# A change to a kernel

A Trainium2 kernel in raw Bass. Each change is traced through the code before it is run; then its result is given, and at the end why.

## The inputs

From the reference program:

~~~python
D_MODEL = 1024
BATCH = 1
SEQ = 256
DEPTH = 1
GDN_HEADS = 8
GDN_HEAD_DIM = 128
GDN_WIDTH = GDN_HEADS * GDN_HEAD_DIM
SSD_HEADS = 16
SSD_HEAD_DIM = 64
SSD_WIDTH = SSD_HEADS * SSD_HEAD_DIM
SSD_GROUPS = 2
SSD_STATE = 128
BC_WIDTH = SSD_GROUPS * SSD_STATE
MIX_WIDTH = GDN_WIDTH + SSD_WIDTH
CONV_K = 7
CHUNK = 64
N_EXPERTS = 16
EXPERT_FF = 512
EC_FACTOR = 2
EPS = 1e-6
DT_MIN = 1e-3
DT_MAX = 0.1
CONV_CH = 3 * GDN_WIDTH + SSD_WIDTH + 2 * BC_WIDTH
GATE_CH = GDN_WIDTH + SSD_WIDTH
SCALAR_CH = 4 * GDN_HEADS + 2 * SSD_HEADS
PROJ_OUT = CONV_CH + GATE_CH + SCALAR_CH
F32 = jnp.float32
DEPTH_2 = 2
BLOCK = 128
NEG = -1e30
MLA_HEADS = 8
MLA_Q_RANK = 256
MLA_KV_RANK = 128
MLA_NOPE = 64
MLA_ROPE = 32
MLA_V = 64
MLA_WIDTH = MLA_HEADS * MLA_V
ROPE_THETA = 10000.0
SWA_HEADS = 8
SWA_KV_HEADS = 2
SWA_GROUP = SWA_HEADS // SWA_KV_HEADS
SWA_HEAD_DIM = 64
SWA_WINDOW = 128
SWA_WIDTH = SWA_HEADS * SWA_HEAD_DIM
SWA_KV_WIDTH = SWA_KV_HEADS * SWA_HEAD_DIM
N_BRANCH = 3
def setup_inputs(seed=0):
    out = dict(first_inputs(seed))
    for name, value in second_inputs(seed + 1).items():
        if name != "x":
            out[name + "_2"] = value
    return out
def setup_inputs(seed=0):
    import zlib
    import numpy as np
    out = dict(_drawn_inputs(seed))
    spreads = {}
    factors = {'conv_b': 3.408,
     'gdn_norm_w': 4.728,
     'ssd_D': 5.606,
     'ssd_norm_w': 3.967,
     'norm2_w': 3.921,
     'b_ada_2': 2.773,
     'g_q_2': 8.0,
     'g_kv_2': 3.103,
     'sink_2': 28.578,
     'lam_k1_2': 8.0,
     'lam_k2_2': 19.842,
     'lam_q2_2': 2.817,
     'g_sub_2': 3.165}
    for name, (base, spread) in spreads.items():
        noise = np.random.default_rng([zlib.crc32(name.encode()), seed]).standard_normal(out[name].shape)
        drawn = base * np.exp(spread * noise) if base else spread * noise
        out[name] = __import__('jax').numpy.asarray(drawn.astype(out[name].dtype))
    for name, factor in factors.items():
        out[name] = (out[name] * factor).astype(out[name].dtype)
    return out
~~~

## The kernel

This version passes the check below. Parts that the changes do not touch are left out, as marked.

~~~python
import math
from contextlib import ExitStack
import concourse.bass as bass
from concourse import mybir
import numpy as np
P = 128
F32 = mybir.dt.float32
F32R = mybir.dt.float32r
ALU = mybir.AluOpType
ACT = mybir.ActivationFunctionType
AX_X = mybir.AxisListType.X
EPS = 1e-6
T = 256
TT = T // P
D = 1024
DK = D // P
GH, GD = 8, 128
# ... lines 18 to 20 left out
CONV_CH = 3 * GH * GD + SH * SP_ + 2 * SG * P
CT = CONV_CH // P
GATE_CH = GH * GD + SH * SP_
# ... lines 24 to 32 left out
L2 = 2
HM, NOPE, ROPE, VM = 8, 64, 32, 64
QK_M = NOPE + ROPE
HS, KVS, DS = 8, 2, 64
HD, DD = 4, 64
# ... lines 38 to 41 left out
BRANCH = 512
RQ, RKV = 256, 128
BIAS_W = 3 * P
# ... lines 45 to 47 left out
RING = 5
COLW = 512
HI = 2048
# ... lines 51 to 57 left out
MODS = 3 * DK
V_GSUB = V_BADA + L2 * MODS
V_C = V_GSUB + L2
class Steps:
    def __init__(self, sem, names):
        self.sem, self.names, self.n = sem, names.split(), 0
    def at(self, name, r=0):
        return r * len(self.names) + self.names.index(name) + 1
    def one(self, name):
        due = self.names[self.n % len(self.names)]
        assert due == name, (due, name)
        self.n += 1
        return 1
# ... lines 71 to 108 left out
def stream_plan():
    plan = [("w_in", 0, 0, DK, n * COLW, COLW) for n in range((CONV_CH + GATE_CH) // COLW)]
# ... lines 111 to 119 left out
    for l in range(L2):
        for b in range(3):
            section = [("w_in_2", l, 0, DK, c0, n) for c0, n in SECTIONS[b]]
# ... lines 123 to 131 left out
SPLIT = ("w_in_2", "w_o_mla_2", "w_o_swa_2", "w_o_diff_2", "w_out_2")
SECTIONS = [[(0, 512), (512, 416)], [(928, 512), (1440, 256), (1696, 512)],
            [(2208, 512), (2720, 512), (3232, 512), (3744, 512)]]
GATES0 = 4256
def hybrid_kernel(nc, A, out, scratch):
    plan = stream_plan()
    parts_of = [(n, i, -(-k * w // HI)) for n, (name, _, _, k, _, w) in enumerate(plan) if name in SPLIT
                for i in range(-(-k * w // HI))]
    n1, n2 = (next(n for n, block in enumerate(plan) if block[0] == name) for name in ("w_gate", "w_in_2"))
    slot = [n % 2 if n < n1 else (n - n1 + 2) % RING if n < n2 else (n - n2) % (RING - 1) for n in range(len(plan))]
    ctx = ExitStack()
    with ctx:
        def sem(name):
            return ctx.enter_context(nc.semaphore(name))
        def sb(name, *dims, where=None):
            return (where or ctx).enter_context(nc.sbuf_tensor(name, [P, *dims], F32))
        def twin(name, *dims, where=None):
            with ExitStack() as first:
                a = sb(name, *dims, where=first)
            return a, (where or ctx).enter_context(nc.sbuf_tensor(name + "_r", [P, *dims], F32R))
        bank = [ctx.enter_context(nc.psum_tensor(f"bank{i}", [P, 512], F32)) for i in range(8)]
# ... lines 153 to 158 stand in the diff
        xT, xT_r = twin("xT", DK, T)
        cols = sb("cols", 4 * P)
        eye = sb("eye", P)
        small = sb("small", 64)
        ccol = sb("ccol", DK)
        modc = sb("modc", L2 * MODS)
# ... lines 165 to 231 left out
        g_post = sb("g_post", L2, D, where=post)
        bias = sb("bias", HS + HD, BIAS_W, where=post)
        s_col = sb("s_col", L2, DK, where=post)
# ... lines 235 to 262 left out
            assert nc.sbuf_bytes_remaining > 0
        with ExitStack() as st:
# ... lines 265 to 270 stand in the diff
            oT, oT_r = twin("oT", BRANCH // P, T, where=st)
            oT_hi, xT_hi = (st.enter_context(nc.sbuf_tensor(n, [P, k, T], F32R)) for n, k in (("oT_hi", BRANCH // P), ("xT_hi", DK)))
            tmp = sb("tmp", 2, 512, where=st)
            nmx = sb("nmx", 2, 2, where=st)
            smx = sb("smx", TT, HS, where=st)
            ssum = sb("ssum", TT, HS, where=st)
# ... lines 277 to 282 stand in the diff
                cqkv = oa[:].rearrange("p t d -> p (t d)")[:, 0:TT * (RQ + RKV + ROPE)].rearrange("p (t n) -> p t n", t=TT)
                cqT = oT[:, 0:3, :]
# ... lines 285 to 300 left out
        landed = [sem(f"landed{i}") for i in range(RING)]
# ... lines 302 to 310 left out
        def parts(block):
            name, i, k0, nk, c0, n = block
# ... lines 313 to 317 left out
        def block_free(n):
            if plan[n][0] in SPLIT:
                return hi_read, max(h for h, part in enumerate(parts_of) if part[0] == n) + 1
# ... lines 321 to 331 stand in the diff
        front_pe = Steps(sem("front_pe"), "cols x0 x1 x2 x3 scal cs")
        front_act = Steps(sem("front_act"), "rms n0 n1 n2 n3 n4 n5 n6 n7 beta eg ed")
        front_dve = Steps(sem("front_dve"), "cols xn0 xn1 g gc done")
# ... lines 335 to 350 left out
        NAT = [(vnat, VT0, t, q) for t in range(TT) for q in range(2)] \
# ... lines 352 to 392 left out
        rt_act = Steps(sem("rt_act"), "rms n0 n1 n2 n3 exp affT")
        rt_dve = Steps(sem("rt_dve"), "xn max aff mask posn sel")
        rt_pe = Steps(sem("rt_pe"), "x0 x1 x2 x3 logits affT posn")
# ... lines 396 to 400 left out
        ex_act = Steps(sem("ex_act"), "silu hT y1")
        ex_dve = Steps(sem("ex_dve"), "h y0")
# ... lines 403 to 410 stand in the diff
        mp_act = Steps(sem("mp_act"), "rms c0 c1")
        mp_dve = Steps(sem("mp_dve"), "cn rope")
        mp_pe = Steps(sem("mp_pe"), "c0 c1")
        tq_pe, tq_act = Steps(sem("tq_pe"), "bank"), Steps(sem("tq_act"), "bank")
        un_s, un_T, un_V = (Steps(sem(f"un_{x}"), "unit") for x in ("s", "T", "V"))
# ... lines 416 to 418 left out
        to_act, to_dve = Steps(sem("to_act"), "t"), Steps(sem("to_dve"), "ss o")
        ot_pe, ot_act = Steps(sem("ot_pe"), "bank"), Steps(sem("ot_act"), "bank")
# ... lines 421 to 437 stand in the diff
                        [("T", 0, 128, None, [(kbT[:, 0, :], 0, 256, ACT.Copy, 1.0)]),
                         ("both", 0, 256, None, [(vb[:, t, :], 256 * t + 128, 256 * t + 256, ACT.Copy, 1.0) for t in range(TT)])],
                        [("nat", 0, 512, t, [(zb[:, t, :], 0, 512, ACT.Silu, 1.0)]) for t in range(TT)]]
# ... lines 441 to 446 stand in the diff
        pj_before = [l * (4 + 8 + 6 + 6) for l in range(L2)]
        def groups(n_b):
# ... lines 449 to 463 left out
        def _(sp):
            sp.dma_start(xres[:], A["x"][0].rearrange("(t p) d -> p t d", p=P)).then_inc(load_x, 16)
# ... lines 466 to 470 left out
            for dst, name in ((brow, "dtb"), (arow, "alog"), (drow, "ssd_D")):
                lo = 0
# ... lines 473 to 500 left out
        def _(pe):
# ... lines 502 to 513 left out
            def part_read():
                pending.append((hi_read, 1))
            part = [0]
            def take_split(name):
                n = taken[0]
                taken[0] += 1
                assert plan[n][0] == name and parts_of[part[0]][:2] == (n, 0), (plan[n], name)
                return parts_of[part[0]][2]
            def next_part():
                h = part[0]
                part[0] += 1
                pe.wait_ge(lo_done.sem, 2 * h + 2)
                _, lo, hi = part_views(h)
                return [hi, lo]
# ... lines 528 to 533 left out
            def mm3(o, a, b, start, stop):
                mm(o, a[0], b[0], start, False)
                mm(o, a[0], b[1], False, False)
                return mm(o, a[1], b[0], False, stop)
            def tr(o, i):
                return release(nc.tensor.transpose(o, i, eye[0:i.shape[0], 0:i.shape[0]]))
# ... lines 540 to 546 left out
                    pe.wait_ge(front_dve.sem, front_dve.at("xn1"))
# ... lines 548 to 647 left out
            pe.wait_ge(front_dve.sem, front_dve.at("done"))
# ... lines 649 to 651 left out
            def q4(b, i, n=1):
                return b[:, i * P:(i + n) * P]
# ... lines 654 to 830 left out
                    pe.wait_ge(rt_dve.sem, rt_dve.at("xn"))
# ... lines 832 to 835 left out
            pe.wait_ge(rt_act.sem, rt_act.at("n3"))
# ... lines 837 to 938 left out
            xs, os_ = [xT_hi[:], xT_r[:]], [oT_hi[:], oT_r[:]]
            def at(pair, *index):
                return [v[index] for v in pair]
            every = slice(None)
            def job_bank(ahead=0):
                n = pj_pe.n + ahead
# ... lines 945 to 951 stand in the diff
                        last = mm3(o[:, i * T:(i + 1) * T], at(w, every, k, slice(i * P, (i + 1) * P)), at(xs, every, k),
                                   k == 0, k == DK - 1)
                last.then_inc(pj_pe.sem, pj_pe.one("job"))
            def gate_sums(w, t, c, o):
                for k in range(DK):
                    last = mm3(o[:, c * T:(c + 1) * T], at(xs, every, k, slice(t * P, (t + 1) * P)), at(w, every, k),
# ... lines 958 to 988 stand in the diff
                                o = job_bank()
                                channel_job(next_part(), n, o)
                                part_read()
                        elif m == 1:
                            w = next_part()
                            for kind, lo, n, t, _ in section:
# ... lines 995 to 1002 left out
                                last.then_inc(pj_pe.sem, pj_pe.one("job"))
                            part_read()
                        else:
                            o = [job_bank(), job_bank(1)]
                            for c in range(m):
                                w = next_part()
                                n = section[0][2] // m
                                for t in range(TT):
                                    for k in range(DK):
                                        last = mm3(o[t][:, c * n:(c + 1) * n], at(xs, every, k, slice(t * P, (t + 1) * P)),
                                                   at(w, every, k), k == 0, k == DK - 1)
                                    if c == m - 1:
# ... lines 1015 to 1020 stand in the diff
                        last.then_inc(mp_pe.sem, mp_pe.one("c0"))
# ... lines 1022 to 1028 stand in the diff
                            for lo, n in ((0, 512), (512, 256)):
                                o = job_bank()
                                for k in range(2):
                                    last = mm(o[:, 0:n], cqT[:, k, t * P:(t + 1) * P], w[:, k, lo:lo + n], k == 0, k == 1)
                                last.then_inc(pj_pe.sem, pj_pe.one("job"))
                        block_read()
                        w = take("w_ukv_2")
                        for t in range(TT):
                            for lo in (0, 512):
                                o = job_bank()
                                mm(o[:, 0:256], cqT[:, 2, t * P:(t + 1) * P], w[:, 0, lo:lo + 256])
# ... lines 1040 to 1046 stand in the diff
                            if i >= 2:
                                pe.wait_ge(tq_act.sem, 8 * l + i - 1)
# ... lines 1049 to 1051 left out
                            last.then_inc(tq_pe.sem, tq_pe.one("bank"))
                        pe.wait_ge(tq_act.sem, 8 * l + 8)
                    pe.wait_ge(pj_act.sem, pj_pe.n)
                    if b == 1:
                        pe.wait_ge(swapped, 32 * (l + 1))
                    if n_b:
                        pe.wait_ge(bo_dve.sem, 4 * n_b)
# ... lines 1059 to 1136 left out
                        last.then_inc(ot_pe.sem, ot_pe.one("bank"))
                    if b < 2:
                        channel_job(next_part(), 2 * P, job_bank())
# ... lines 1140 to 1175 stand in the diff
            def link(ins):
                n_chain[0] += 1
                ins.then_inc(act_chain, 1)
                act.wait_ge(act_chain, n_chain[0])
            def f(o, i, fn, scale=1.0, bias=0.0, **kw):
                return nc.scalar.activation(o, i, fn, scale=scale, bias=bias, **kw)
            def split_hi(h, most=99):
                for q in range(hi_done.n, min(2 * h + 2, 2 * len(parts_of), hi_done.n + most)):
                    n = parts_of[q // 2][0]
# ... lines 1185 to 1192 stand in the diff
            act.wait_ge(load_x, 16)
            for t in range(TT):
                link(f(xn[:, t, :], xres[:, t, :], ACT.Square, accum_out=small[:, t:t + 1]))
            rms(small[:, 0:2], small[:, 2:4], D).then_inc(front_act.sem, front_act.one("rms"))
# ... lines 1197 to 1202 left out
            f(ccol[:], cols[:, V_C:V_C + DK], ACT.Silu).then_inc(c_ready, 1)
# ... lines 1204 to 1265 left out
            act.wait_ge(front_dve.sem, front_dve.at("done"))
# ... lines 1267 to 1352 left out
            rms(small[:, 0:2], small[:, 2:4], D).then_inc(rt_act.sem, rt_act.one("rms"))
# ... lines 1354 to 1373 left out
            for gi in range(NE // EG):
# ... lines 1375 to 1377 left out
                f(hid[:, gi % 2, :], bank[0][:], ACT.Silu).then_inc(ex_act.sem, ex_act.one("silu"))
                act.wait_ge(ex_pe.sem, ex_pe.at("hT", gi))
                f(hidT[:, gi % 2, :], bank[2][:], ACT.Copy).then_inc(ex_act.sem, ex_act.one("hT"))
                act.wait_ge(ex_pe.sem, ex_pe.at("y1", gi))
                f(ysb[:, gi, 512:1024], bank[5][:], ACT.Copy).then_inc(ex_act.sem, ex_act.one("y1"))
            split_hi(1)
            for t in range(TT):
                act.wait_ge(cmb_dve.sem, cmb_dve.at(f"h{t}"))
                link(f(xn2[:, t, :], xres[:, t, :], ACT.Square, accum_out=small[:, t:t + 1]))
            rms(small[:, 0:2], small[:, 2:4], D).then_inc(cmb_act.sem, cmb_act.one("rms"))
            read = [0]
            def hi_before(n):
                split_hi(read[0] + n)
# ... lines 1391 to 1423 stand in the diff
                            elif job[0] == "nat" and j == 0:
# ... lines 1425 to 1440 stand in the diff
                            v = V_GQ + 2 * l + i
                            last = f(cqT[:, i, :], bank[0][:, i * T:(i + 1) * T], ACT.Copy, scale=cols[:, v:v + 1])
                        last.then_inc(mp_act.sem, mp_act.one("c0"))
                        act.wait_ge(mp_pe.sem, mp_pe.at("c1", l))
                        f(cqT[:, 2, :], bank[1][:, 0:T], ACT.Copy, scale=cols[:, V_GKV + l:V_GKV + l + 1]
                          ).then_inc(mp_act.sem, mp_act.one("c1"))
# ... lines 1447 to 1450 left out
                        for i in range(8):
                            act.wait_ge(tq_pe.sem, 8 * l + i + 1)
                            dst = qmT if i < 4 else kmT
                            f(dst[0:QK_M, 2 * (i % 4):2 * (i % 4) + 2, :], bank[i % 2][0:QK_M, :].rearrange("p (a n) -> p a n", a=2),
                              ACT.Copy).then_inc(tq_act.sem, tq_act.one("bank"))
                        if n_b:
                            act.wait_ge(bo_dve.sem, 4 * n_b)
# ... lines 1458 to 1466 left out
                            act.wait_ge(to_dve.sem, to_dve.at("ss", r))
# ... lines 1468 to 1479 left out
                    for it in range(UNITS + 1):
                        if it < UNITS:
# ... lines 1482 to 1487 left out
                            for m in range(2):
                                src = bank[u % 2][:, m * T:(m + 1) * T] if b == 0 else prob[:, u % 2, m, :]
                                last = f(prob[:, u % 2, m, :], src, ACT.Exp, scale=SCALE_M if b == 0 else 1.0,
                                         bias=nmx[:, u % 2, m:m + 1], accum_out=ssum[:, t, 2 * i + m:2 * i + m + 1])
# ... lines 1492 to 1516 left out
                    for i in range(2):
                        act.wait_ge(ot_pe.sem, 2 * n_b + i + 1)
                        f(oT[:, 2 * i:2 * i + 2, :], bank[4 + i][:].rearrange("p (a n) -> p a n", a=2), ACT.Copy,
                          scale=g_sub[:, l:l + 1] if b == 2 else 1.0).then_inc(ot_act.sem, ot_act.one("bank"))
                    if b < 2:
                        hi_before(1)
                        do_job(proj_jobs(b + 1)[0][1])
                    hi_before(2)
# ... lines 1525 to 1543 stand in the diff
            def link(ins):
                n_chain[0] += 1
                ins.then_inc(dve_chain, 1)
                dve.wait_ge(dve_chain, n_chain[0])
            def split_lo(h, most=99):
                for q in range(lo_done.n, min(2 * h + 2, 2 * len(parts_of), lo_done.n + most)):
                    raw_, lo, hi = piece(q)
                    dve.wait_ge(hi_done.sem, q + 1)
                    tt(lo, raw_, hi.bitcast(F32), ALU.subtract).then_inc(lo_done.sem, lo_done.one("piece"))
            def split(x, hi, lo, done, step):
                link(nc.vector.tensor_copy(hi, x))
                tt(lo, x, hi.bitcast(F32), ALU.subtract).then_inc(done.sem, done.one(step))
            def inverse(v):
                link(nc.vector.reciprocal(v, v))
            tt, ts, stt = nc.vector.tensor_tensor, nc.vector.tensor_scalar, nc.vector.scalar_tensor_tensor
            nc.vector.memset(raw[:], 0.0).then_inc(margins, 1)
            nc.vector.memset(one32[:], 1.0 / 32).then_inc(c_ready, 1)
            dve.wait_ge(front_act.sem, front_act.at("rms"))
# ... lines 1562 to 1590 left out
            ts(neg_eg[:], eg[:], -1.0, None, ALU.mult).then_inc(front_dve.sem, front_dve.one("done"))
# ... lines 1592 to 1794 left out
            dve.wait_ge(rt_act.sem, rt_act.at("rms"))
# ... lines 1796 to 1798 left out
            last.then_inc(rt_dve.sem, rt_dve.one("xn"))
            nc.vector.memset(ones_t[:], 1.0)
            dve.wait_ge(rt_dve.sem, rt_dve.at("xn"))
            link(nc.vector.tensor_copy(xn2_hi[:], xn2[:]))
            dve.wait_ge(rt_pe.sem, rt_pe.at("x3"))
# ... lines 1804 to 1878 left out
            dve.wait_ge(cmb_dve.sem, cmb_dve.at("h1"))
            for t in range(TT):
                stt(out=xres[:, t, :], in0=xres[:, t, :], scalar=small[:, 2 + t:3 + t], in1=f_norm[:], op0=ALU.mult,
                    op1=ALU.mult).then_inc(cmb_dve.sem, cmb_dve.one(f"done{t}"))
            def rotate(x1, x2, shape, o1, o2):
# ... lines 1884 to 1892 left out
                tt(w[2], x2, c[0], ALU.mult)
# ... lines 1894 to 1917 stand in the diff
                                last = ts(cqkv[:, t, lo:lo + n], cqkv[:, t, lo:lo + n], stat3[:, 4 + 2 * i + t:5 + 2 * i + t], None,
# ... lines 1919 to 1923 left out
                        dve.wait_ge(pj_act.sem, jobs)
                        qv = qm.rearrange("p t (h n) -> p t h n", h=HM)
                        kv = kf.rearrange("p t (h n) -> p t h n", h=HM)
                        x1, x2 = qv[:, :, :, NOPE:NOPE + 16], qv[:, :, :, NOPE + 16:QK_M]
# ... lines 1928 to 1936 left out
                    def maxima(u):
# ... lines 1938 to 1943 left out
                        if b:
                            if g_ >= 2:
                                dve.wait_ge(un_T.sem, g_ - 1)
                            w0 = (1 - t) * P
# ... lines 1948 to 1983 left out
                                                    ).then_inc(to_dve.sem, to_dve.one("ss"))
# ... lines 1985 to 1992 left out
                            nc.vector.reciprocal(rr[:, t, :], ssum[:, t, :]).then_inc(to_dve.sem, to_dve.one("ss"))
                            dve.wait_ge(to_dve.sem, to_dve.at("ss", 2 * n_b + t))
# ... lines 1995 to 2016 left out
                              os_dve, "bank")
# ... lines 2018 to 2026 stand in the diff
                            ins = tt(v, gv, bank[i][:], ALU.mult)
# ... lines 2028 to 2030 left out
                        ins.then_inc(bo_dve.sem, bo_dve.one("q"))
                    read += 2
# ... lines 2033 to 2056 stand in the diff
            def link(ins):
                n_chain[0] += 1
                ins.then_inc(pool_chain, 1)
                pool.wait_ge(pool_chain, n_chain[0])
# ... lines 2061 to 2174 left out
~~~

## The check

Each version is built for the chip and then run in the instruction-level simulator with its race detector on. The run must end, and the outputs must be finite and agree with the reference within bounds. A version can fail by a data race, a semaphore race, a deadlock, NaN or inf, wrong values, a read of memory that it has not written, or a refusal by the build. The simulator fills memory that was never written with NaN and refuses most reads of bytes that still belong to an earlier tile.

## Change 1, to the kernel above

~~~diff
--- before.py
+++ after.py
@@ -153,6 +153,8 @@
         ring, ring_r = zip(*[twin(f"ring{i}", BLK) for i in range(RING - 1)])
         with ExitStack() as first:
             ring += (sb(f"ring{RING - 1}", BLK, where=first),)
+        with ExitStack() as first:
+            hq_r = first.enter_context(nc.sbuf_tensor("hq_r", [P, 2, HI], F32R))
         qkT = sb("qkT", 2 * HM, T)
         w_hi, w_hi_r = zip(*[twin(f"w_hi{i}", HI) for i in range(2)])
         xres = sb("xres", TT, D)
@@ -265,6 +267,8 @@
             y = sb("y", TT, D, where=st)
             xn3 = y
             z = [sb(f"z{i}", TT, BRANCH, where=st) for i in range(2)]
+            with ExitStack() as first:
+                hp_r = first.enter_context(nc.sbuf_tensor("hp_r", [P, HI], F32R))
             prob = sb("prob", 2, 2, T, where=st)
             probT = sb("probT", 2, 512, where=st)
             oa = sb("oa", TT, BRANCH, where=st)
@@ -277,6 +281,8 @@
             rr = sb("rr", TT, HS, where=st)
             krt = sb("krt", TT, ROPE, where=st)
             stat3 = sb("stat3", 16, where=st)
+            with ExitStack() as first:
+                hg_r = first.enter_context(nc.sbuf_tensor("hg_r", [P, HI], F32R))
             gs = sb("gs", TT, D, where=st)
             qm, kf = [v[:].rearrange("p t d -> p (t d)")[:, 0:TT * HM * QK_M].rearrange("p (t n) -> p t n", t=TT) for v in (y, gs)]
             with ExitStack() as s2:
@@ -321,11 +327,23 @@
             return used, sum(block[0] not in SPLIT for block in plan[:n + 1])
         hi_done, lo_done = Steps(sem("hi_done"), "piece"), Steps(sem("lo_done"), "piece")
         hi_read = sem("hi_read")
+        hi_home, home_of = [], {}
+        for h, (n, i, m) in enumerate(parts_of):
+            name, l, _, _, c0, w = plan[n]
+            if name == "w_in_2" and l and (c0, w) == SECTIONS[0][0]:
+                home = ("g", "p")[i]
+            elif name == "w_in_2" and (c0, w) == SECTIONS[0][1] or name == "w_out_2" and c0 == 0:
+                home = ("q0", "q1")[i]
+            else:
+                home = ("w0", "w1")[sum(v[0] in ("w0", "w1") for v in hi_home) % 2]
+            hi_home.append((home, home_of.get(home)))
+            home_of[home] = h
+        homes = dict(w0=w_hi_r[0][:], w1=w_hi_r[1][:], q0=hq_r[:, 0, :], q1=hq_r[:, 1, :], g=hg_r[:], p=hp_r[:])
         def part_views(h):
             n, i, m = parts_of[h]
             nk, w = plan[n][3], plan[n][5]
             return [v[slot[n]][:, 0:nk * w].rearrange("p (k n) -> p k n", k=nk)[:, :, i * w // m:(i + 1) * w // m]
-                    for v in (ring, ring_r)] + [w_hi_r[h % 2][:, 0:nk * w // m].rearrange("p (k n) -> p k n", k=nk)]
+                    for v in (ring, ring_r)] + [homes[hi_home[h][0]][:, 0:nk * w // m].rearrange("p (k n) -> p k n", k=nk)]
         def piece(q):
             return [v[:, q % 2 * v.shape[1] // 2:(q % 2 + 1) * v.shape[1] // 2] for v in part_views(q // 2)]
         act_chain, dve_chain, pool_chain = sem("act_chain"), sem("dve_chain"), sem("pool_chain")
@@ -403,8 +421,8 @@
         cmb_pe = Steps(sem("cmb_pe"), "q")
         cmb_dve = Steps(sem("cmb_dve"), "h0 h1 done0 done1")
         cmb_act = Steps(sem("cmb_act"), "rms")
-        ln_act = Steps(sem("ln_act"), "rms n0 n1 n2 n3")
-        ln_dve = Steps(sem("ln_dve"), "xn")
+        ln_act = Steps(sem("ln_act"), "rms0 n0 n1 rms1 n2 n3")
+        ln_dve = Steps(sem("ln_dve"), "xn0 xn1")
         ln_pe = Steps(sem("ln_pe"), "x0 x1 x2 x3")
         xs_dve, os_dve = Steps(sem("xs_dve"), "x0 x1 x2 x3 y0 y1 y2 y3"), Steps(sem("os_dve"), "bank")
         pj_pe, pj_act = Steps(sem("pj_pe"), "job"), Steps(sem("pj_act"), "job")
@@ -421,17 +439,16 @@
         bo_pe, bo_dve = Steps(sem("bo_pe"), "q"), Steps(sem("bo_dve"), "q")
         yt_pe, yt_act = Steps(sem("yt_pe"), "bank"), Steps(sem("yt_act"), "bank")
         w2_pe = Steps(sem("w2_pe"), "q")
-        w2_act = Steps(sem("w2_act"), "sq rms")
-        w2_dve = Steps(sem("w2_dve"), "ss x0 x1")
+        w2_act = Steps(sem("w2_act"), "rms0 rms1")
+        w2_dve = Steps(sem("w2_dve"), "x0 x1")
         swapped, x_done = sem("swapped"), sem("x_done")
         def proj_jobs(b):
             def flat(v):
                 return v.rearrange("p a n -> p (a n)")
             zb = z[b % 2]
             if b == 0:
-                return [[("nat", 0, 512, t, [(cqkv[:, t, :], 0, 416, ACT.Copy, 1.0), (zb[:, t, 0:96], 416, 512, ACT.Silu, 1.0)])
-                         for t in range(TT)],
-                        [("nat", 0, 416, t, [(zb[:, t, 96:512], 0, 416, ACT.Silu, 1.0)]) for t in range(TT)]]
+                return [[("nat", 0, 512, t, [(cqkv[:, t, :], 0, 416, ACT.Copy, 1.0), (zb[:, t, 0:96], 416, 512, ACT.Silu, 1.0)]),
+                         ("nat", 0, 416, t, [(zb[:, t, 96:512], 0, 416, ACT.Silu, 1.0)])] for t in range(TT)]
             if b == 1:
                 return [[("T", i * 256, 256, None, [(flat(qbT[:, 2 * i:2 * i + 2, :]), 0, 512, ACT.Copy, DS ** -0.5)])
                          for i in range(2)],
@@ -441,6 +458,9 @@
             return [[("T", i * 256, 256, None, [(flat(dst[:, 2 * i:2 * i + 2, :]), 0, 512, ACT.Copy, s)]) for i in range(2)]
                     for dst, s in ((qcT, DD ** -0.5), (kcT, 1.0))] + \
                    [[("nat", 0, 512, t, [(vc[:, t, :], 0, 512, ACT.Copy, 1.0)]) for t in range(TT)]]
+        def bank_of(n):
+            b, j = branch_of(n)
+            return bank[(6, 4, 7, 5)[j % 4] if b == 0 else 4 + (j + 2) % 4]
         def branch_of(n):
             n %= 12 + 6 + 6
             return (0, n) if n < 12 else (1, n - 12) if n < 18 else (2, n - 18)
@@ -945,7 +965,7 @@
                 _, j = branch_of(n)
                 if j >= 4:
                     pe.wait_ge(pj_act.sem, n - 3)
-                return bank[4 + (j + 2) % 4]
+                return bank_of(n)
             def channel_job(w, n, o):
                 for i in range(n // P):
                     for k in range(DK):
@@ -958,31 +978,54 @@
                                k == 0, k == DK - 1)
                 if c:
                     last.then_inc(gt_pe.sem, gt_pe.one("group"))
-            def gate_early(c):
-                if c == 0:
+            early = {}
+            def gate_early(c, t):
+                if (c, t) == (0, 0):
                     take_split("w_in_2")
-                w = next_part()
-                for t in range(TT):
-                    gate_sums(w, t, c, bank[2 + t])
-                part_read()
+                if t == 0:
+                    early[c] = next_part()
+                gate_sums(early[c], t, c, bank[2 + t])
+                if t:
+                    part_read()
+            def normed_transposes(l, t):
+                pe.wait_ge(ln_dve.sem, ln_dve.at(f"xn{t}", l))
+                for i in range(2):
+                    for j in range(4):
+                        k = 4 * i + j
+                        last = tr(q4(bank[2 * t + i], j), xn3[:, t, k * P:(k + 1) * P])
+                    last.then_inc(ln_pe.sem, ln_pe.one(f"x{2 * t + i}"))
+            def first_jobs(l, t, sections):
+                pe.wait_ge(xs_dve.sem, xs_dve.at(f"x{2 * t + 1}", l))
+                if l:
+                    pe.wait_ge(w2_dve.sem, w2_dve.at(f"x{t}", l - 1))
+                for ws, (kind, lo, n, _, _) in zip(sections, proj_jobs(0)[t]):
+                    o = job_bank()
+                    if t == 0:
+                        m = take_split("w_in_2")
+                    else:
+                        m = len(ws)
+                    for c in range(m):
+                        if t == 0:
+                            ws.append(next_part())
+                        for k in range(DK):
+                            last = mm3(o[:, c * n // m:(c + 1) * n // m], at(xs, every, k, slice(t * P, (t + 1) * P)), at(ws[c], every, k),
+                                       k == 0, k == DK - 1)
+                        if t:
+                            part_read()
+                    last.then_inc(pj_pe.sem, pj_pe.one("job"))
             for l in range(L2):
-                for i in range(4):
-                    if i == 0:
-                        pe.wait_ge(ln_dve.sem, l + 1)
-                    for j in range(4):
-                        k, t = 2 * i + j // 2, j % 2
-                        last = tr(q4(bank[i], j), xn3[:, t, k * P:(k + 1) * P])
-                    last.then_inc(ln_pe.sem, ln_pe.one(f"x{i}"))
+                sections = [], []
+                if l == 0:
+                    normed_transposes(0, 0)
+                first_jobs(l, 0, sections)
+                normed_transposes(l, 1)
+                first_jobs(l, 1, sections)
                 for b in range(3):
                     n_b = 3 * l + b
-                    if b == 0:
-                        pe.wait_ge(xs_dve.sem, xs_dve.at("x3", l))
-                        if l:
-                            pe.wait_ge(w2_dve.sem, w2_dve.at("x1", l - 1))
-                    else:
+                    if b:
                         pe.wait_ge(gt_act.sem, groups(n_b))
                         pe.wait_ge(ot_act.sem, 2 * n_b)
-                    for section in proj_jobs(b)[0 if b == 0 else 1:]:
+                    for section in proj_jobs(b)[1:] if b else []:
                         m = take_split("w_in_2")
                         if section[0][0] == "T" and m > 1:
                             for _, _, n, _, _ in section:
@@ -1015,6 +1058,7 @@
                                         last.then_inc(pj_pe.sem, pj_pe.one("job"))
                                 part_read()
                     if b == 0:
+                        gate_early(0, 0)
                         pe.wait_ge(mp_dve.sem, mp_dve.at("cn", l))
                         for j in range(4):
                             last = tr(q4(bank[0], j), cqkv[:, j % 2, j // 2 * P:(j // 2 + 1) * P])
@@ -1022,7 +1066,7 @@
                         for j in range(2):
                             last = tr(q4(bank[1], j), cqkv[:, j, RQ:RQ + RKV])
                         last.then_inc(mp_pe.sem, mp_pe.one("c1"))
-                        gate_early(0)
+                        gate_early(0, 1)
                         w = take("w_uq_2")
                         pe.wait_ge(mp_act.sem, mp_act.at("c1", l))
                         for t in range(TT):
@@ -1040,7 +1084,8 @@
                                 mm(o[:, 256:512], cqT[:, 2, t * P:(t + 1) * P], w[:, 0, lo + 256:lo + 512]
                                    ).then_inc(pj_pe.sem, pj_pe.one("job"))
                         block_read()
-                        gate_early(1)
+                        gate_early(1, 0)
+                        gate_early(1, 1)
                         pe.wait_ge(mp_dve.sem, mp_dve.at("rope", l))
                         for i in range(8):
                             src = qm if i < 4 else kf
@@ -1140,36 +1185,42 @@
                         part_read()
                     take_split(("w_o_mla_2", "w_o_swa_2", "w_o_diff_2")[b])
                     pe.wait_ge(os_dve.sem, 2 * n_b + 2)
+                    ws = []
                     for i in range(4):
-                        half, t = i // 2, i % 2
+                        half, t = (i % 2, i // 2) if b == 2 else (i // 2, i % 2)
                         if t == 0:
-                            w = next_part()
+                            ws.append(next_part())
                         for k in range(BRANCH // P):
-                            last = mm3(bank[i][:], at(os_, every, k, slice(t * P, (t + 1) * P)), at(w, every, k),
+                            last = mm3(bank[i][:], at(os_, every, k, slice(t * P, (t + 1) * P)), at(ws[half], every, k),
                                        k == 0, k == BRANCH // P - 1)
                         last.then_inc(bo_pe.sem, bo_pe.one("q"))
                         if t:
                             part_read()
-                for i in range(4):
-                    if i % 2 == 0:
-                        pe.wait_ge(bo_dve.sem, 12 * l + 8 + i + 2)
-                    for j in range(4):
-                        k, t = 2 * i + j // 2, j % 2
-                        last = tr(q4(bank[i], j), y[:, t, k * P:(k + 1) * P])
-                    last.then_inc(yt_pe.sem, yt_pe.one("bank"))
-                pe.wait_ge(xs_dve.sem, xs_dve.at("y3", l))
+                for t in range(TT):
+                    pe.wait_ge(bo_dve.sem, 12 * l + 8 + 2 * t + 2)
+                    for i in range(2):
+                        for j in range(4):
+                            k = 4 * i + j
+                            last = tr(q4(bank[2 * t + i], j), y[:, t, k * P:(k + 1) * P])
+                        last.then_inc(yt_pe.sem, yt_pe.one("bank"))
                 pe.wait_ge(gt_act.sem, groups_end(3 * l + 2))
-                for half in range(2):
-                    take_split("w_out_2")
-                    for c in range(2):
-                        w = next_part()
-                        for t in range(TT):
+                ws = []
+                for t in range(TT):
+                    pe.wait_ge(xs_dve.sem, xs_dve.at(f"y{2 * t + 1}", l))
+                    for half in range(2):
+                        if t == 0:
+                            take_split("w_out_2")
+                        for c in range(2):
+                            if t == 0:
+                                ws.append(next_part())
                             for k in range(DK):
                                 last = mm3(bank[4 + 2 * half + t][:, c * T:(c + 1) * T], at(xs, every, k, slice(t * P, (t + 1) * P)),
-                                           at(w, every, k), k == 0, k == DK - 1)
-                            if c:
-                                last.then_inc(w2_pe.sem, w2_pe.one("q"))
-                        part_read()
+                                           at(ws[2 * half + c], every, k), k == 0, k == DK - 1)
+                            if t:
+                                part_read()
+                        last.then_inc(w2_pe.sem, w2_pe.one("q"))
+                if l < L2 - 1:
+                    normed_transposes(l + 1, 0)
         @block.scalar
         def _(act):
             n_chain = [0]
@@ -1185,8 +1236,15 @@
                     raw_, _, hi = piece(q)
                     if q % 2 == 0:
                         act.wait_ge(landed[slot[n]], arrived(n))
-                        if q >= 4:
-                            act.wait_ge(hi_read, q // 2 - 1)
+                        home, before = hi_home[q // 2]
+                        if before is not None:
+                            act.wait_ge(hi_read, before + 1)
+                        elif home == "q0":
+                            act.wait_ge(*block_free(max(m for m in range(n2) if slot[m] == RING - 1)))
+                        if plan[n][0] == "w_out_2" and home == "q0":
+                            act.wait_ge(un_V.sem, 8 * (3 * plan[n][1] + 3))
+                        if home == "g":
+                            act.wait_ge(bo_dve.sem, 12 * plan[n][1])
                     f(hi, raw_, ACT.Copy).then_inc(hi_done.sem, hi_done.one("piece"))
             def rms(ssq, r, n):
                 return f(r, ssq, ACT.Sqrt, scale=1.0 / n, bias=EPS)
@@ -1391,33 +1449,53 @@
                 read[0] += n
             def do_job(job):
                 act.wait_ge(pj_pe.sem, pj_act.n + 1)
-                o = bank[4 + (branch_of(pj_act.n)[1] + 2) % 4]
+                o = bank_of(pj_act.n)
                 for dst, lo, hi, fn, s in job[4]:
                     last = f(dst, o[:, lo:hi], fn, scale=s)
                 last.then_inc(pj_act.sem, pj_act.one("job"))
+            def ln_squares(l, t):
+                if l == 0:
+                    act.wait_ge(cmb_dve.sem, cmb_dve.at(f"done{t}"))
+                else:
+                    act.wait_ge(w2_dve.sem, w2_dve.at(f"x{t}", l - 1))
+                link(f(xn3[:, t, :], xres[:, t, :], ACT.Square, accum_out=small[:, t:t + 1]))
+                rms(small[:, t:t + 1], small[:, 2 + t:3 + t], D).then_inc(ln_act.sem, ln_act.one(f"rms{t}"))
+            def ln_copies(l, t):
+                for i in range(2):
+                    act.wait_ge(ln_pe.sem, ln_pe.at(f"x{2 * t + i}", l))
+                    for j in range(4):
+                        k = 4 * i + j
+                        last = f(xT[:, k, t * P:(t + 1) * P], bank[2 * t + i][:, j * P:(j + 1) * P], ACT.Identity,
+                                 scale=s_col[:, l, k:k + 1], bias=modc[:, l * MODS + k:l * MODS + k + 1])
+                    last.then_inc(ln_act.sem, ln_act.one(f"n{2 * t + i}"))
+            def latent_squares(t):
+                act.wait_ge(pj_act.sem, pj_act.n)
+                for i, (lo, n) in enumerate(((0, RQ), (RQ, RKV))):
+                    last = f(tmp[:, 0, 0:n], cqkv[:, t, lo:lo + n], ACT.Square, accum_out=stat3[:, 2 * i + t:2 * i + t + 1])
+                    link(last)
+            ln_squares(0, 0)
+            ln_copies(0, 0)
+            ln_squares(0, 1)
+            ln_copies(0, 1)
             for l in range(L2):
-                for t in range(TT):
-                    if l == 0:
-                        act.wait_ge(cmb_dve.sem, cmb_dve.at(f"done{t}"))
-                    else:
-                        act.wait_ge(w2_dve.sem, w2_dve.at(f"x{t}", l - 1))
-                    link(f(xn3[:, t, :], xres[:, t, :], ACT.Square, accum_out=small[:, t:t + 1]))
-                rms(small[:, 0:2], small[:, 2:4], D).then_inc(ln_act.sem, ln_act.one("rms"))
-                for i in range(4):
-                    act.wait_ge(ln_pe.sem, ln_pe.at(f"x{i}", l))
-                    for j in range(2):
-                        k = 2 * i + j
-                        last = f(xT[:, k, :], bank[i][:, j * T:(j + 1) * T], ACT.Identity, scale=s_col[:, l, k:k + 1],
-                                 bias=modc[:, l * MODS + k:l * MODS + k + 1])
-                    last.then_inc(ln_act.sem, ln_act.one(f"n{i}"))
-                split_hi(read[0] + 1)
+                split_hi(read[0] + 3)
                 for b in range(3):
                     n_b = 3 * l + b
                     if n_b >= 2:
                         act.wait_ge(to_dve.sem, to_dve.at("o", 2 * (n_b - 2) + 1))
-                    for s_i, section in enumerate(proj_jobs(b)):
-                        if b and s_i == 0:
-                            continue
+                    if b == 0:
+                        (first, second), (third, fourth) = proj_jobs(0)
+                        do_job(first)
+                        latent_squares(0)
+                        do_job(second)
+                        do_job(third)
+                        latent_squares(1)
+                        rms(stat3[:, 0:2], stat3[:, 4:6], RQ)
+                        rms(stat3[:, 2:4], stat3[:, 6:8], RKV).then_inc(mp_act.sem, mp_act.one("rms"))
+                        do_job(fourth)
+                        read[0] += 4
+                        split_hi(read[0] + 1)
+                    for section in proj_jobs(b)[1:] if b else []:
                         for j, job in enumerate(section):
                             if job[0] == "T":
                                 hi_before(1)
@@ -1425,16 +1503,6 @@
                                 hi_before(2)
                             do_job(job)
                         split_hi(read[0] + 1)
-                        if b == 0 and s_i == 0:
-                            act.wait_ge(pj_act.sem, pj_act.n)
-                            for t in range(TT):
-                                for i, (lo, n) in enumerate(((0, RQ), (RQ, RKV))):
-                                    last = f(tmp[:, 0, 0:n], cqkv[:, t, lo:lo + n], ACT.Square,
-                                             accum_out=stat3[:, 2 * i + t:2 * i + t + 1])
-                                    link(last)
-                            link(f(stat3[:, 4:6], stat3[:, 0:2], ACT.Ln, scale=1.0 / RQ, bias=EPS))
-                            link(f(stat3[:, 6:8], stat3[:, 2:4], ACT.Ln, scale=1.0 / RKV, bias=EPS))
-                            f(stat3[:, 4:8], stat3[:, 4:8], ACT.Exp, scale=-0.5).then_inc(mp_act.sem, mp_act.one("rms"))
                     if b == 0:
                         act.wait_ge(mp_pe.sem, mp_pe.at("c0", l))
                         for i in range(2):
@@ -1525,19 +1593,27 @@
                     if b == 2:
                         split_hi(read[0] + 1)
                 for i in range(4):
+                    t, half = i // 2, i % 2
                     act.wait_ge(yt_pe.sem, 4 * l + i + 1)
-                    f(xT[:, 2 * i:2 * i + 2, :], bank[i][:].rearrange("p (a n) -> p a n", a=2), ACT.Copy
+                    f(xT_hi[:, 4 * half:4 * half + 4, t * P:(t + 1) * P], bank[i][:].rearrange("p (a n) -> p a n", a=4), ACT.Copy
                       ).then_inc(yt_act.sem, yt_act.one("bank"))
-                for i in range(4):
-                    if i % 2 == 0:
-                        hi_before(2)
-                    act.wait_ge(w2_pe.sem, 4 * l + i + 1)
-                    half, t = i // 2, i % 2
-                    last = f(tmp[:, 0, :], bank[4 + i][:], ACT.Square, accum_out=stat3[:, 8 + 2 * half + t:9 + 2 * half + t])
-                    link(last)
-                f(stat3[:, 14:16], stat3[:, 8:10], ACT.Identity, bias=0.0).then_inc(w2_act.sem, w2_act.one("sq"))
-                act.wait_ge(w2_dve.sem, w2_dve.at("ss", l))
-                rms(stat3[:, 12:14], stat3[:, 12:14], D).then_inc(w2_act.sem, w2_act.one("rms"))
+                hi_before(4)
+                for t in range(TT):
+                    for half in range(2):
+                        act.wait_ge(w2_pe.sem, 4 * l + 2 * t + half + 1)
+                        c = 8 + 2 * t
+                        link(f(oa[:, half, :], bank[4 + 2 * half + t][:], ACT.Square, accum_out=stat3[:, c + half:c + half + 1]))
+                        if half == 0:
+                            link(f(stat3[:, c:c + 1], stat3[:, c:c + 1], ACT.Identity, scale=1.0 / D, bias=EPS))
+                    f(stat3[:, 12 + t:13 + t], stat3[:, c + 1:c + 2], ACT.Sqrt, scale=1.0 / D, bias=stat3[:, c:c + 1]
+                      ).then_inc(w2_act.sem, w2_act.one(f"rms{t}"))
+                    if l < L2 - 1:
+                        if t == 0:
+                            split_hi(read[0])
+                        ln_squares(l + 1, t)
+                        if t == 0:
+                            split_hi(read[0] + 1)
+                        ln_copies(l + 1, t)
         @block.vector
         def _(dve):
             n_chain = [0]
@@ -1894,24 +1970,27 @@
                 link(tt(w[3], x1, c[1], ALU.mult))
                 tt(o1, w[0], w[1], ALU.subtract)
                 link(tt(o2, w[2], w[3], ALU.add))
+            def normed_tokens(l, t):
+                dve.wait_ge(ln_act.sem, ln_act.at(f"rms{t}", l))
+                inverse(small[:, 2 + t:3 + t])
+                ts(xn3[:, t, :], xres[:, t, :], small[:, 2 + t:3 + t], None, ALU.mult).then_inc(ln_dve.sem, ln_dve.one(f"xn{t}"))
+            def split_tokens(l, t):
+                for i in range(2):
+                    dve.wait_ge(ln_act.sem, ln_act.at(f"n{2 * t + i}", l))
+                    k, n = slice(4 * i, 4 * i + 4), slice(t * P, (t + 1) * P)
+                    split(xT[:, k, n], xT_hi[:, k, n], xT_r[:, k, n], xs_dve, f"x{2 * t + i}")
             read = 0
+            split_lo(read + 1)
+            for t in range(TT):
+                normed_tokens(0, t)
+                split_tokens(0, t)
             for l in range(L2):
-                if l == 0:
-                    split_lo(read + 1)
-                dve.wait_ge(ln_act.sem, ln_act.at("rms", l))
-                inverse(small[:, 2:4])
-                for t in range(TT):
-                    last = ts(xn3[:, t, :], xres[:, t, :], small[:, 2 + t:3 + t], None, ALU.mult)
-                last.then_inc(ln_dve.sem, ln_dve.one("xn"))
-                for i in range(4):
-                    dve.wait_ge(ln_act.sem, ln_act.at(f"n{i}", l))
-                    split(xT[:, 2 * i:2 * i + 2, :], xT_hi[:, 2 * i:2 * i + 2, :], xT_r[:, 2 * i:2 * i + 2, :], xs_dve, f"x{i}")
-                split_lo(read + 1)
+                split_lo(read + 3)
                 for b in range(3):
                     n_b = 3 * l + b
                     if b == 0:
-                        split_lo(read + 3)
                         dve.wait_ge(mp_act.sem, mp_act.at("rms", l))
+                        inverse(stat3[:, 4:8])
                         rotate(cqkv[:, :, 384:400], cqkv[:, :, 400:416], [P, TT, 16], krt[:, :, 0:16], krt[:, :, 16:32])
                         for t in range(TT):
                             for i, (lo, n) in enumerate(((0, RQ), (RQ, RKV))):
@@ -2018,9 +2097,9 @@
                     split_lo(read + 1)
                     dve.wait_ge(gt_act.sem, groups_end(n_b))
                     for i in range(4):
-                        half, t = i // 2, i % 2
+                        half, t = (i % 2, i // 2) if b == 2 else (i // 2, i % 2)
                         if i == 2:
-                            split_lo(read + 2)
+                            split_lo(read + (3 if b == 2 else 2))
                         dve.wait_ge(bo_pe.sem, 4 * n_b + i + 1)
                         v, gv = y[:, t, half * 512:(half + 1) * 512], gs[:, t, half * 512:(half + 1) * 512]
                         if b == 0:
@@ -2033,24 +2112,32 @@
                     if b < 2:
                         split_lo(read + 1)
                 for i in range(4):
+                    t, half = i // 2, i % 2
                     dve.wait_ge(yt_act.sem, 4 * l + i + 1)
-                    split(xT[:, 2 * i:2 * i + 2, :], xT_hi[:, 2 * i:2 * i + 2, :], xT_r[:, 2 * i:2 * i + 2, :], xs_dve, f"y{i}")
-                split_lo(read + 4)
+                    k, n = slice(4 * half, 4 * half + 4), slice(t * P, (t + 1) * P)
+                    tt(xT_r[:, k, n], bank[i][:].rearrange("p (a n) -> p a n", a=4), xT_hi[:, k, n].bitcast(F32), ALU.subtract
+                       ).then_inc(xs_dve.sem, xs_dve.one(f"y{i}"))
+                split_lo(read + 3)
                 read += 4
-                dve.wait_ge(w2_act.sem, w2_act.at("sq", l))
-                tt(stat3[:, 12:14], stat3[:, 8:10], stat3[:, 10:12], ALU.add).then_inc(w2_dve.sem, w2_dve.one("ss"))
-                dve.wait_ge(w2_act.sem, w2_act.at("rms", l))
-                inverse(stat3[:, 12:14])
-                for i in range(4):
-                    t, half = i // 2, i % 2
-                    cols_ = slice(half * 512, (half + 1) * 512)
-                    link(stt(out=tmp[:, i % 2, :], in0=bank[4 + 2 * half + t][:], scalar=stat3[:, 12 + t:13 + t], in1=g_post[:, l, cols_],
-                             op0=ALU.mult, op1=ALU.mult))
-                    last = tt(xres[:, t, cols_], xres[:, t, cols_], tmp[:, i % 2, :], ALU.add)
-                    if l == L2 - 1:
-                        last.then_inc(x_done, 1)
-                    elif half:
-                        last.then_inc(w2_dve.sem, w2_dve.one(f"x{t}"))
+                for t in range(TT):
+                    dve.wait_ge(w2_act.sem, w2_act.at(f"rms{t}", l))
+                    inverse(stat3[:, 12 + t:13 + t])
+                    for half in range(2):
+                        cols_ = slice(half * 512, (half + 1) * 512)
+                        link(stt(out=tmp[:, half, :], in0=bank[4 + 2 * half + t][:], scalar=stat3[:, 12 + t:13 + t],
+                                 in1=g_post[:, l, cols_], op0=ALU.mult, op1=ALU.mult))
+                        last = tt(xres[:, t, cols_], xres[:, t, cols_], tmp[:, half, :], ALU.add)
+                        if l == L2 - 1:
+                            last.then_inc(x_done, 1)
+                        elif half:
+                            last.then_inc(w2_dve.sem, w2_dve.one(f"x{t}"))
+                    if l < L2 - 1:
+                        if t == 0:
+                            split_lo(read)
+                        normed_tokens(l + 1, t)
+                        if t == 0:
+                            split_lo(read + 1)
+                        split_tokens(l + 1, t)
         @block.gpsimd
         def _(pool):
             n_chain = [0]
~~~

### Trace

1. The diff in order.
 - `hq_r`, `hp_r` and `hg_r` are new F32R overlays of freed space, with `hi_home` and `homes` choosing where each high part lives.
 - `ln_act` becomes `rms0 n0 n1 rms1 n2 n3`, and `ln_dve` becomes `xn0 xn1`. `w2_act` and `w2_dve` are renamed.
 - `proj_jobs(0)` is regrouped by token tile, and `bank_of` gives banks 6, 4, 7, 5 for branch 0.
 - PE: `gate_early(c, t)`, `normed_transposes`, `first_jobs`, the output projection reordered by token for b == 2, per-token transposes of y, `w_out_2` per token, and the next layer's first transposes.
 - ACT: new waits in `split_hi`, plus `ln_squares`, `ln_copies`, `latent_squares`, and a Square into `oa`.
 - DVE: `normed_tokens`, `split_tokens`, new `split_lo` targets, and direct reads of PSUM for the y parts.

2. Overlays. `hq_r` is 2 * 2048 * 4 = 16384 bytes, placed where `ring4` was opened and freed. `qkT` is 16 * 256 * 4 = 16384 bytes and takes the same place. `hp_r` is 8192 bytes over `prob` (4096) and `probT` (4096). `hg_r` is 8192 bytes over `gs` (2 * 1024 * 4). Each is freed at once, so the allocated total does not grow. Sizes match.

3. Step names. ACT's layer 0 calls are `ln_squares(0,0)`, `ln_copies(0,0)`, `ln_squares(0,1)`, `ln_copies(0,1)`. They give rms0, n0, n1, rms1, n2, n3, which is the new order of `ln_act`. PE gives x0, x1 and then x2, x3. DVE gives xn0, x0, x1, then xn1, x2, x3. No `one` assertion fails here.

4. Does `ln_squares(0,0)` disturb the statistics of the other token? It starts after `done0` and writes `small[:, 0:1]` and `small[:, 2:3]`. The `done1` instruction reads `small[:, 3:4]`. The bytes are disjoint, so this closes.

5. Parts. `parts_of` uses ceil(k*w/2048). Section (0,512) gives 4096/2048 = 2 parts, h = 0, 1. Section (512,416) gives ceil(3328/2048) = 2 parts, h = 2, 3. Each part has two pieces, so `next_part` for h waits `lo_done` >= 2h+2: 2, 4, 6, 8.

6. What does PE need before x2 in layer 0? Its order is `normed_transposes(0, 0)`, `first_jobs(l, 0, sections)`, `normed_transposes(l, 1)`. In `first_jobs` at t = 0, `zip(sections, proj_jobs(0)[t])` has two entries, widths 512 and 416, because `proj_jobs(0)[0]` now holds both jobs of token tile 0. Each entry takes m = 2 and calls `next_part()` twice. So PE waits `lo_done` >= 2, 4, 6 and 8 before any x2 transpose.

7. What has ACT split by then? The printed call before the combine norms is `split_hi(1)`, whose limit is min(4, ...), so `hi_done` reaches 4 (h = 0, 1). The next call is `split_hi(read[0] + 3)`, first in the layer loop. It stands after `ln_copies(0, 1)`. That copy waits `ln_pe.at("x2", 0)` = 3.

8. And DVE? It runs `split_lo(read + 1)`, up to piece 3, giving `lo_done` = 4. It then runs `normed_tokens(0,0)`, `split_tokens(0,0)`, `normed_tokens(0,1)`, `split_tokens(0,1)`, and only then `split_lo(read + 3)`. `split_tokens(0,1)` waits `ln_act.at("n2", 0)` = 5.

9. Stepping the three queues:
 - ACT posts rms0 (`ln_act` 1), DVE posts xn0, PE posts x0 and x1 (`ln_pe` 2), ACT posts n0 and n1 (3), DVE posts `xs_dve` 2.
 - PE enters `first_jobs(0,0)`: the wait for `xs_dve` >= 2 passes, h = 0 passes at `lo_done` 2, h = 1 passes at 4, and the first job goes to bank 6. For h = 2 it needs 6 and `lo_done` is 4.
 - ACT does `ln_squares(0,1)` (`ln_act` 4), then stands at `ln_pe` >= 3 while the value is 2.
 - DVE does xn1 (`ln_dve` 2), then stands at `ln_act` >= 5 while the value is 4.
 - PE needs piece 4 from DVE, DVE needs n2 from ACT, and ACT needs x2 from PE. That is a closed cycle.

10. Could an unprinted, unchanged line have split parts 2 and 3 sooner? In the old code part 2 reused `w_hi_r[0]`, and `split_hi` waited `hi_read` >= q//2 - 1 = 1 at q = 4. The first `part_read` for a part comes from PE's layer 0 jobs, after the normed transposes. An early call with target above 1 would have hung the passing version, since ACT had not yet issued the norms that those jobs need. So the left-out lines cannot bring `hi_done` above 4 at this point, and `split_lo` pieces wait for `hi_done` in turn. Extra homes in `homes` permit an earlier split of h = 2, 3, but no call asks for it.

11. Does another engine break the cycle? The only increments of `lo_done`, `ln_act` and `ln_pe` in the printed code are those of DVE, ACT and PE above. The Trainium skill's overview says each engine has its own instruction stream, synchronised only through semaphores. A wait at the head of a stream therefore keeps its later split from issuing.

12. Layer 1 has the same form. ACT calls `split_hi(read[0] + 1)` and then `ln_copies(1,0)` and `ln_copies(1,1)`, with read + 3 only afterwards. PE wants four parts in `first_jobs(1,0)` before x2. Layer 0 stops first.

13. Remaining places, briefly. w2 for t = 0 uses banks 4 and 6, and `first_jobs(1,0)` uses 6 and 4 after waiting `w2_dve` x0. w2 for t = 1 uses 5 and 7, and the later jobs wait x1. `split_tokens(1,0)` writes tokens 0:128 of `xT_hi` after w2 for t = 1 has read tokens 128:256, since PE issues `normed_transposes(l + 1, 0)` behind w2. The y split `tt` reads one PSUM input, which is legal on VectorE. None of these comes before the stop.

14. Weighing: the cycle in step 9 depends on no timing, because every wait in it is short by fixed counts, and it comes early in the second block. The accesses before it (banks 0, 1 and 6, `small`, `xn3`) show no fault in the printed lines. The forecast is a hang in layer 0, with PE at `lo_done` >= 6, ACT at `ln_pe` >= 3 and DVE at `ln_act` >= 5.

Verdict before the run: it deadlocks (chance of passing: 4 in 100).

### Result

The version deadlocked.

~~~text
DeadlockException: Deadlock detected!
simulate(): machine quiescent with 60 timeline(s) still parked — deadlock:
  core 0 I-11156: parked on SemWait { wait: SyncWait { sync_type: semaphore, id: 208, ant_name: Some("pj_act"), wait_mode: sem_ge_imm, wait_value: Some(15), wait_reg: None }, receive_overhead_ns: 8 }
  core 0 I-2519: parked on SemWait { wait: SyncWait { sync_type: semaphore, id: 112, ant_name: Some("lo_done"), wait_mode: sem_ge_imm, wait_value: Some(6), wait_reg: None }, receive_overhead_ns: 29 }
~~~

## Trying a fix

Steps 6 to 9 found this. The message's `lo_done` wait of 6 is PE's wait for part 2 before x2. The `pj_act` wait of 15 counts later jobs and is likely only downstream. Step 12's layer 1 cycle needs the same cure.

~~~diff
--- before.py
+++ after.py
@@ -1477,4 +1477,5 @@
             ln_copies(0, 0)
             ln_squares(0, 1)
+            split_hi(read[0] + 3)
             ln_copies(0, 1)
             for l in range(L2):
@@ -1612,6 +1613,5 @@
                             split_hi(read[0])
                         ln_squares(l + 1, t)
-                        if t == 0:
-                            split_hi(read[0] + 1)
+                        split_hi(read[0] + (3 if t else 1))
                         ln_copies(l + 1, t)
         @block.vector
@@ -1984,4 +1984,6 @@
             for t in range(TT):
                 normed_tokens(0, t)
+                if t:
+                    split_lo(read + 3)
                 split_tokens(0, t)
             for l in range(L2):
@@ -2136,6 +2138,5 @@
                             split_lo(read)
                         normed_tokens(l + 1, t)
-                        if t == 0:
-                            split_lo(read + 1)
+                        split_lo(read + (3 if t else 1))
                         split_tokens(l + 1, t)
         @block.gpsimd
~~~

ACT and DVE now split parts 2 and 3 of each layer before they wait for x2 and n2, so PE gets `lo_done` 8 in layer 0 and can issue x2. In layer 1 the q0 and q1 homes wait only for `w_out_2` reads that PE releases for token tile 1 beforehand. Piece order and space are unchanged. The risk is a second fault, never reached so far: a race in an overlay, or a left-out split that comes after PE's earlier `gate_early(0, 0)`. Chance of passing: 66 in 100.

The patched version passed the check.

The run confirms that the patched order ends with correct outputs and no reported race; it was not run on a chip. The patch cures the cycle and keeps the per-token handover, but ACT's second-token copies and DVE's second-token splits now stand behind parts 2 and 3. No run tested the layer 1 hunks alone. The later calls `split_hi(read[0] + 3)` and `split_lo(read + 3)` at the head of the layer loop now find nothing to split. The `pj_act` waiter is downstream by the printed code: the only printed increment of `pj_act` is in `do_job`, and ACT calls `do_job` only after `ln_copies(0, 1)`, where its stream is blocked.

## Why change 1 failed

The rule comes from the code plus the Trainium skill's overview page: engines run separate instruction streams and meet only through semaphores, so a split that stands behind a blocked wait in its own stream cannot issue. Before the change, PE issued all the normed transposes of a layer before its first `next_part()`, so ACT and DVE could finish the copies and splits of both tokens and then go on to parts 2 and 3. A chip would hang too (not run).

The trace in hindsight. Step 9 decided it. Recounted: `ln_act` n2 is 5, `ln_pe` x2 is 3, 8 * 416 = 3328 gives two parts, and the overlays are 16384, 8192 and 8192 bytes. Step 10 inferred that left-out lines split nothing beyond part 1; the parked wait agrees with that. The failing run never reached step 12's layer 1 cycle; the patched version changes those lines too. The trace did not predict the `pj_act` waiter, which the message does not tie to an engine. Step 13's bank and token checks concern code that the failing run did not reach; the patched version ran through it and passed.

To carry over. When a consumer is moved to take more split parts before it issues a producer step, count the parts each splitting engine has issued by then, and check that no part taken before that step has its split behind a wait that needs the step, directly or through another engine. Splits of parts that are taken only later may stand behind it.
